# A change to a kernel

A Trainium2 kernel in raw Bass. Each change is traced through the code before it is run; then its result is given, and at the end why.

## The inputs

From the reference program:

~~~python
D_MODEL = 1024
BATCH = 1
SEQ = 1024
DEPTH = 2
DEC_BATCH = 8
DEC_SEQ = 4
PAST_LEN = 8192
PAGE_SIZE = 128
HEAD_DIM = 64
A_HEADS = 8
A_KV_HEADS = 2
CMP_LEN = 32
CMP_STRIDE = 16
CMP_HID = 128
SEL_BLOCK = 64
N_SEL = 16
SWA_WIN = 512
B_HEADS = 4
DILATIONS = ((128, 1), (512, 4), (2048, 16))
C_HEADS = 16
C_KV_HEADS = 4
NUM_BUCKETS = 32
MAX_DISTANCE = 2048
Q_BLOCK = 128
RMS_EPS = 1e-6
NEG = -1e30
TINY = 1e-30
FORCE = 1e9
N_EVEN = (DEPTH + 1) // 2
N_ODD = DEPTH // 2
A_WIDTH = A_HEADS * HEAD_DIM
B_WIDTH = B_HEADS * HEAD_DIM
C_WIDTH = C_HEADS * HEAD_DIM
KV_A = A_KV_HEADS * HEAD_DIM
KV_C = C_KV_HEADS * HEAD_DIM
BIAS_HEADS = A_HEADS + len(DILATIONS) * B_HEADS
EVEN_SIZES = (A_WIDTH, 2 * KV_A, 2 * KV_A, 2 * KV_A, 3 * A_HEADS, A_WIDTH) + (3 * B_WIDTH,) * len(DILATIONS) + (B_WIDTH,)
ODD_SIZES = (C_WIDTH, KV_C, KV_C, C_HEADS, C_WIDTH)
EVEN_IN = sum(EVEN_SIZES)
ODD_IN = sum(ODD_SIZES)
F32 = jnp.float32
kernel_name = 'nsa_dilated_fox_hybrid_step'
def setup_inputs(seed: int = 0) -> dict:
    key = jax.random.key(seed)
    keys = iter(jax.random.split(key, 32))
    n_pages = PAST_LEN // PAGE_SIZE
    n_pool = (5 * DEC_BATCH * n_pages + 3) // 4
    def nrm(shape, scale=1.0):
        return scale * jax.random.normal(next(keys), shape, F32)
    page_table = jax.random.permutation(next(keys), n_pool)[:DEC_BATCH * n_pages].reshape(DEC_BATCH, n_pages).astype(jnp.int32)
    return {
        'x_prompt': nrm((BATCH, SEQ, D_MODEL)),
        'x_sample': nrm((DEC_BATCH, DEC_SEQ, D_MODEL)),
        'cache_nsa': nrm((N_EVEN, n_pool, PAGE_SIZE, 4, A_KV_HEADS, HEAD_DIM)),
        'cache_nsa_win': nrm((N_EVEN, DEC_BATCH, min(SWA_WIN, PAST_LEN), 2, A_KV_HEADS, HEAD_DIM)),
        'cache_dil_w128': nrm((N_EVEN, DEC_BATCH, min(DILATIONS[0][0], PAST_LEN), 2, B_HEADS, HEAD_DIM)),
        'cache_dil_w512': nrm((N_EVEN, DEC_BATCH, min(DILATIONS[1][0], PAST_LEN), 2, B_HEADS, HEAD_DIM)),
        'cache_dil_w2048': nrm((N_EVEN, DEC_BATCH, min(DILATIONS[2][0], PAST_LEN), 2, B_HEADS, HEAD_DIM)),
        'cache_fox': nrm((N_ODD, n_pool, PAGE_SIZE, 2, C_KV_HEADS, HEAD_DIM)),
        'cache_fox_logf': jax.nn.log_sigmoid(2.0 + nrm((N_ODD, n_pool, PAGE_SIZE, C_HEADS))),
        'page_table': page_table,
        'rel_bias': nrm((NUM_BUCKETS, BIAS_HEADS), 0.5),
        'norm_e': 1.0 + nrm((N_EVEN, D_MODEL), 0.05),
        'w_in_e': nrm((N_EVEN, D_MODEL, EVEN_IN), D_MODEL ** -0.5),
        'cmp_pe': nrm((N_EVEN, 2, CMP_LEN, HEAD_DIM), 0.1),
        'cmp_w1': nrm((N_EVEN, 2, CMP_LEN * HEAD_DIM, CMP_HID), (CMP_LEN * HEAD_DIM) ** -0.5),
        'cmp_w2': nrm((N_EVEN, 2, CMP_HID, HEAD_DIM), CMP_HID ** -0.5),
        'w_out_e': nrm((N_EVEN, A_WIDTH + B_WIDTH, D_MODEL), (A_WIDTH + B_WIDTH) ** -0.5),
        'norm_o': 1.0 + nrm((N_ODD, D_MODEL), 0.05),
        'w_in_o': nrm((N_ODD, D_MODEL, ODD_IN), D_MODEL ** -0.5),
        'b_f': 2.0 + nrm((N_ODD, C_HEADS), 0.1),
        'w_out_o': nrm((N_ODD, C_WIDTH, D_MODEL), C_WIDTH ** -0.5),
        'norm_f': 1.0 + nrm((D_MODEL,), 0.05),
    }
def setup_inputs(seed=0):
    import zlib
    import numpy as np
    out = dict(_drawn_inputs(seed))
    spreads = {}
    factors = {'cache_nsa': 3.221, 'cmp_pe': 4.245}
    for name, (base, spread) in spreads.items():
        noise = np.random.default_rng([zlib.crc32(name.encode()), seed]).standard_normal(out[name].shape)
        drawn = base * np.exp(spread * noise) if base else spread * noise
        out[name] = jnp.asarray(drawn.astype(out[name].dtype))
    for name, factor in factors.items():
        out[name] = (out[name] * factor).astype(out[name].dtype)
    return out
~~~

## The kernel

This version passes the check below. Parts that the changes do not touch are left out, as marked.

~~~python
import math
from contextlib import ExitStack, contextmanager
import numpy as np
import concourse.bass as bass
from concourse import mybir
F32 = mybir.dt.float32
ALU = mybir.AluOpType
ACT = mybir.ActivationFunctionType
AX = mybir.AxisListType
ds = bass.ds
D_MODEL = 1024
SEQ = 1024
DEC_BATCH = 8
# ... lines 14 to 21 left out
CMP_LEN, CMP_STRIDE, CMP_HID = 32, 16, 128
# ... lines 23 to 28 left out
N_ALL = SEQ + N_TOK
TILES = SEQ // 128
BIAS_HEADS = A_HEADS + 3 * B_HEADS
N_PAGES = PAST // PAGE
# ... lines 33 to 40 left out
CMP_OUT = [(8 * N_PAGES - 1), (SEQ // CMP_STRIDE - 1)]
# ... lines 42 to 123 left out
    for src, dst in ((E.cache_nsa_win, E.o_win_sample), (E.cache_dil_w128, E.o_dil0_sample), (E.cache_dil_w512, E.o_dil1_sample),
                     (E.cache_dil_w2048, E.o_dil2_sample)):
# ... lines 126 to 139 left out
def project(nc, E, name, sources, gain, weights, out, width, chunks, tail, with_chunk=None, beside=None):
    KT = D_MODEL // 128
    XS, WS = 4, 3
    cuts = [(c * width, width) for c in range(chunks)] + ([(chunks * width, tail)] if tail else [])
    NC = len(cuts)
    NT = TILES + 1
    size = lambda t: 128 if t < TILES else N_TOK
    with ExitStack() as s:
        sb = lambda n, sh, d=F32: s.enter_context(nc.sbuf_tensor(f"{name}_{n}", sh, d))
        sem = s.enter_context(signals(nc, name))
        PS = E.PS
        xT = sb("xT", [128, KT, N_ALL])
# ... lines 152 to 158 left out
        (sumsq, mean, root, normed, turned, xt_done, prod, evac, g_in, junk) = map(sem, (
            "sumsq", "mean", "root", "normed", "turned", "xt_done", "prod", "evac", "g_in", "junk"))
        x_in = [sem(f"x_in{i}") for i in range(XS)]
        w_in = [sem(f"w_in{i}") for i in range(WS)]
        stored = [sem(f"stored{t}") for t in range(NT)]
# ... lines 164 to 169 left out
        with nc.Block() as block:
# ... lines 171 to 226 left out
                def hold(signal, value_):
                    if value_ > 0:
                        dve.wait_ge(signal, value_)
                        dve.sem_inc(junk, 1)
# ... lines 231 to 267 left out
            def _(pe):
                def hold(signal, value_):
                    if value_ > 0:
                        pe.wait_ge(signal, value_)
                        pe.sem_inc(junk, 1)
                def turn(i):
                    n = size(i)
                    hold(normed, i + 1)
                    hold(xt_done, i)
                    for k in range(KT):
                        last = nc.tensor.transpose(PS[:, k * n:(k + 1) * n], xn[0:n, i % 2, k * 128:(k + 1) * 128], E.ident[0:n, 0:n])
                    last.then_inc(turned, 1)
# ... lines 280 to 301 left out
class Gates:
    NP = DEC_BATCH // 2
    STEPS = 9
    CHUNK, NT = FC // 368, TILES + 1
# ... lines 306 to 315 left out
        self.nc, self.E, self.junk = nc, E, junk
        self.table = sb("table", [128, self.NP], mybir.dt.int32)
        self.after, self.after2 = sb("after", [128, 128]), sb("after2", [128, 128])
# ... lines 319 to 325 left out
        nc, E = self.nc, self.E
# ... lines 327 to 359 left out
        nc, E = self.nc, self.E
        w, x = job // self.STEPS, job % self.STEPS
        def hold(signal, value_):
            if value_ > 0:
                pe.wait_ge(signal, value_)
                pe.sem_inc(self.junk, 1)
# ... lines 366 to 404 left out
        V, E = self.nc.vector, self.E
        w, x = job // self.STEPS, job % self.STEPS
        def hold(signal, value_):
            if value_ > 0:
                dve.wait_ge(signal, value_)
                dve.sem_inc(self.junk, 1)
# ... lines 411 to 458 left out
        V = self.nc.vector
# ... lines 460 to 463 left out
        nc, E = self.nc, self.E
# ... lines 465 to 483 left out
        self.nc, self.E, self.junk = nc, E, junk
# ... lines 485 to 490 left out
        E = self.E
        pool.dma_start(self.oh[:], E.c_oh_rows).then_inc(self.oh_in, 16)
        pool.dma_start(self.ohc[:], E.c_oh_cmp_p[:, 0:60]).then_inc(self.ohc_in, 16)
        at = 0
        for k, _, nh in self.KINDS:
# ... lines 496 to 506 left out
        nc, E = self.nc, self.E
        def hold(signal, value_):
            if value_ > 0:
                pe.wait_ge(signal, value_)
                pe.sem_inc(self.junk, 1)
# ... lines 512 to 527 left out
        V, E = self.nc.vector, self.E
# ... lines 529 to 537 left out
        elif job in (19, 23):
# ... lines 539 to 545 left out
def prompt_pairs(nc, E, name, pairs):
    NPAIR = len(pairs)
    with ExitStack() as s:
        sb = lambda n, sh: s.enter_context(nc.sbuf_tensor(f"{name}_{n}", sh, F32))
        sem = s.enter_context(signals(nc, name))
        PS = E.PS
# ... lines 552 to 558 left out
        S = sb("S", [128, 4, 2, 1024])
# ... lines 560 to 565 left out
        (score, s_free, limit, prob, turned, value, oT_ok, fin_mm, fin_ok, stored, junk, prep_mm, prep_ok, masked, rd_ok) = map(sem, (
            "score", "s_free", "limit", "prob", "turned", "value", "oT_ok", "fin_mm", "fin_ok", "stored", "junk", "prep_mm", "prep_ok",
            "masked", "rd_ok"))
        copied = [sem("copied0"), sem("copied1")]
# ... lines 570 to 576 left out
        units, unit_at = [], []
# ... lines 578 to 629 left out
        with nc.Block() as block:
# ... lines 631 to 704 left out
            def _(pe):
# ... lines 706 to 711 left out
                def hold(signal, value_):
                    if fresh(signal, value_):
                        pe.wait_ge(signal, value_)
                        pe.sem_inc(junk, 1)
# ... lines 716 to 757 left out
                def turn(i):
                    p, n = steps[i]
                    kw = KW[p]
                    at = -1
                    for g, _, places in groups(i):
                        hold(copied[g % 2], g // 2)
                        for x, (h, j) in enumerate(places):
                            if h != at:
                                wait(prob, 2 * i + h + 1)
                                at = h
                            last = nc.tensor.transpose(t_at(g, kw, 128 * x, 128 * x + 128), S[:, i % 4, h, j * kw:j * kw + kw], E.ident[:])
                        last.then_inc(turned, 1)
# ... lines 770 to 787 left out
                def finish(p, half):
                    bank6()
                    done["fin"] += 1
                    wait(oT_ok, 2 * p + half + 1)
                    for i in range(4):
                        last = nc.tensor.transpose(PS[:, PREP + 128 * i:PREP + 128 * i + 128], oT[:, half, 128 * i:128 * i + 128], E.ident[:])
                    last.then_inc(fin_mm, 1)
# ... lines 795 to 816 left out
            def _(dve):
# ... lines 818 to 824 left out
                def hold(signal, value_):
                    if fresh(signal, value_):
                        dve.wait_ge(signal, value_)
                        dve.sem_inc(junk, 1)
# ... lines 829 to 831 left out
                def limits(i):
# ... lines 833 to 873 left out
                    for x in range(parts - 1):
                        V.tensor_tensor(m, m, m2[:, x].unsqueeze(2), ALU.max)
                        dve.drain()
                    V.tensor_scalar(st[:, i % 4].unsqueeze(2), m, -1.0, -0.1 * NEG, ALU.mult, ALU.min).then_inc(limit, 1)
                def copies(i):
                    p, n = steps[i]
                    for g, x, places in groups(i):
                        if g % 2:
                            dve.wait_ge(turned, g + 1)
                            n = 128 * len(places)
                            V.tensor_copy(pT[0:KW[p], i % 2, 128 * x:128 * x + n], t_at(g, KW[p], 0, n)).then_inc(copied[1], 1)
                def finish(p, half):
                    u = p % 2
                    x = o[:, u, 4 * half:4 * half + 4]
                    hold(fin_mm, 2 * p + half + 1)
                    V.tensor_scalar(rd[:], x[:, :, :, HD + 1], TINY, None, ALU.max)
                    dve.drain()
                    V.reciprocal(rd[:], rd[:])
                    dve.drain()
                    V.tensor_tensor(x[:, :, :, 0:HD], PS[:, PREP:PREP + 512].rearrange("p (n h d) -> p n h d", n=4, h=2),
                                    rd[:].unsqueeze(3).to_broadcast([128, 4, 2, HD]), ALU.mult).then_inc(fin_ok, 1)
                for i in range(3):
                    limits(i)
                for i, (p, n) in enumerate(steps):
                    copies(i)
                    if i + 3 < len(steps):
                        limits(i + 3)
                    if n == 6:
                        finish(p, 0)
                    if p and n == 2:
                        finish(p - 1, 1)
                finish(NPAIR - 1, 1)
            @block.scalar
            def _(act):
                def prepare(p, j):
                    kind, x = preps[p][j]
                    u = p % 2
                    if kind == "f" and p >= 2:
                        act.wait_ge(s_free, unit_at[TILES * (p - 1)])
                        act.sem_inc(junk, 1)
                    act.wait_ge(prep_mm, prep_at[p] + j + 1)
                    if kind == "q":
                        nc.scalar.activation(qT[:, u, 512 * x:512 * x + 512], PS[:, PREP:PREP + 512], ACT.Copy, scale=SCALE).then_inc(prep_ok, 1)
                    elif kind == "k":
# ... lines 918 to 922 left out
                def probs(i):
                    p, n = steps[i]
                    act.wait_ge(limit, i + 1)
                    for h in range(2):
                        x = S[:, i % 4, h, 0:length[i]]
                        nc.scalar.activation(x, x, ACT.Exp, bias=st[:, i % 4, h:h + 1], accum_out=o[:, p % 2, n, h, HD + 1:HD + 2]).then_inc(prob, 1)
                def copies(i):
                    p, n = steps[i]
                    for g, x, places in groups(i):
                        if g % 2 == 0:
                            act.wait_ge(turned, g + 1)
                            n = 128 * len(places)
                            nc.scalar.activation(pT[0:KW[p], i % 2, 128 * x:128 * x + n], t_at(g, KW[p], 0, n), ACT.Copy).then_inc(copied[0], 1)
                def half_out(p, half):
                    if p:
                        act.wait_ge(fin_mm, 2 * p + half - 1)
                        act.sem_inc(junk, 1)
                    act.wait_ge(value, 2 * p + half + 1)
                    nc.scalar.activation(oT[:, half], PS[:, OUT:OUT + 512], ACT.Copy).then_inc(oT_ok, 1)
# ... lines 942 to 945 left out
                for i, (p, n) in enumerate(steps):
                    early, late = prep_slots(p + 1, n)
                    copies(i)
# ... lines 949 to 952 left out
                    if n == 4:
                        half_out(p, 0)
                    if p and n == 0:
                        half_out(p - 1, 1)
                    for j in late:
                        prepare(p + 1, j)
# ... lines 959 to 989 stand in the diff
        zero_out = sem("zero_out")
# ... lines 991 to 1001 stand in the diff
            u, q = source[n]
# ... lines 1003 to 1009 stand in the diff
            else:
                at = 32 * h + 8 * q
                _, pages = nc.values_load_multi_w_load_instructions(E.page_table[b:b + 1, at:at + 8], engines=(eng.engine,),
                                                                    min_val=0, max_val=N_POOL - 1,
                                                                    skip_runtime_bounds_check_because="the page table names pages of the pool")
                for i in range(8):
# ... lines 1016 to 1038 stand in the diff
                    for u in range(NU):
                        if n in (first_group[min(u + 3, NU)] + 3, first_group[min(u + 3, NU)] + 4):
                            store(sp, u)
                for u in range(NU - 3, NU):
# ... lines 1043 to 1056 stand in the diff
            def _(pe):
                def hold(signal, value_):
# ... lines 1059 to 1068 stand in the diff
                        hold(copied[l], k - 1)
                    for l in range(2):
                        for i in range(4):
# ... lines 1072 to 1126 stand in the diff
                def hold(signal, value_):
# ... lines 1128 to 1215 stand in the diff
    OUTS = (E.OA[0], E.OA[2], E.OB[1], E.OB[2], E.OB[0])
    BK = (None, None, 1, 2, 0)
    kind = lambda x: KINDS[x // 2]
    keys_of = lambda x: 512 if x < 4 else 128
    heads = lambda x: 8 if x < 4 else 4
    width = lambda x: 128 if x < 4 else 256
    groups_of = lambda x: 2 if kind(x) in ("b1", "b2") else 1
    first_group = [4 * sum(groups_of(y) for y in range(x)) for x in range(NX + 1)]
    n_loads = lambda x: 2 if kind(x) == "cmp" else 1
    fills = lambda x, n: sum(n_loads(y) for y in range(n % KS, x + 1, KS))
    with ExitStack() as s:
        sb = lambda n, sh: s.enter_context(nc.sbuf_tensor(f"{name}_{n}", sh, F32))
        sem = s.enter_context(signals(nc, name))
        PS = E.PS
        kv = sb("kv", [128, KS, 4, 2048])
# ... lines 1231 to 1241 left out
        (ra_in, rw_in, rb_in, ohc_in, ohw_in, ohb_in, c_in, zeroed, paired, tabs_ok, rows_mm, q_ok, tab_mm, tab_ok, sn_mm, sn_ok, junk) = map(sem, (
            "ra_in", "rw_in", "rb_in", "ohc_in", "ohw_in", "ohb_in", "c_in", "zeroed", "paired", "tabs_ok", "rows_mm", "q_ok", "tab_mm",
            "tab_ok", "sn_mm", "sn_ok", "junk"))
        (turned, scored, s_free, maxed, expd, pt_mm, pt_ok, valued, fin, imp_mm, a_ok, sum_mm, ranked, picked) = map(sem, (
            "turned", "scored", "s_free", "maxed", "expd", "pt_mm", "pt_ok", "valued", "fin", "imp_mm", "a_ok", "sum_mm", "ranked", "picked"))
        tcopied, stored = ([sem(f"{n}{i}") for i in range(2)] for n in ("tcopied", "stored"))
        kv_in = [[sem(f"kv_in{n}_{j}") for j in range(4)] for n in range(KS)]
        caches = {"b0": E.cache_dil_w128, "b1": E.cache_dil_w512, "b2": E.cache_dil_w2048}
        def load(eng, x, j):
# ... lines 1251 to 1254 left out
            if k == "cmp":
                eng.dma_start(t[:, 0:512], E.kc_s[b].rearrange("(p i) w -> p (i w)", p=128)).then_inc(signal, 16)
                eng.dma_start(t[:, 512:1024], E.vc_s[b].rearrange("(p i) w -> p (i w)", p=128)).then_inc(signal, 16)
            elif k == "win":
                eng.dma_start(t[:, 0:1024], E.cache_nsa_win[0, b].rearrange("(p i) x g d -> p (i x g d)", p=128)).then_inc(signal, 16)
            elif k == "b0":
# ... lines 1261 to 1271 left out
        with ExitStack() as s2:
# ... lines 1273 to 1276 left out
            with nc.Block() as block:
# ... lines 1278 to 1286 left out
                def _(pool):
                    nc.gpsimd.memset(qa[:], 0.0)
                    nc.gpsimd.memset(qb[:], 0.0)
                    nc.gpsimd.memset(qt[:], 0.0).then_inc(zeroed, 1)
# ... lines 1291 to 1293 left out
                    nc.gpsimd.memset(pTm[:], 0.0).then_inc(zeroed, 1)
# ... lines 1295 to 1304 left out
                    def hold(signal, value_):
                        pe.wait_ge(signal, value_)
                        pe.sem_inc(junk, 1)
# ... lines 1308 to 1348 left out
                def _(dve):
                    V = nc.vector
                    def hold(signal, value_):
                        dve.wait_ge(signal, value_)
                        dve.sem_inc(junk, 1)
# ... lines 1354 to 1366 left out
                    for g in range(2):
# ... lines 1368 to 1370 left out
                        for k in range(3):
                            for p in range(2):
                                n = 128 + 32 * (2 * k + p)
                                src, c = PS[d, n:n + 32].rearrange("d (b t) -> d b t", t=4), 8 * p + 4 * g
# ... lines 1375 to 1392 left out
        S = sb("S", [128, 2, NN + 512])
        pT = sb("pT", [128, 2, 512])
        def evict(eng, x, js, e):
            G = groups_of(x)
            for j in js:
                for p in range(G):
                    n = first_group[x] + j * G + p
                    if n % 2 == e:
# ... lines 1401 to 1405 left out
                        dst, ps = kT[:, x % 2, j, 512 * p:512 * p + w], PS[:, 512 * e:512 * e + w]
                        last = nc.vector.tensor_copy(dst, ps) if e else nc.scalar.activation(dst, ps, ACT.Copy)
                        last.then_inc(tcopied[e], 1)
        with nc.Block() as block:
# ... lines 1410 to 1440 left out
                def hold(signal, value_):
                    if fresh(signal, value_):
                        pe.wait_ge(signal, value_)
                        pe.sem_inc(junk, 1)
# ... lines 1445 to 1528 left out
            def _(dve):
                V = nc.vector
                def hold(signal, value_):
                    if value_ > 0:
                        dve.wait_ge(signal, value_)
                        dve.sem_inc(junk, 1)
                def limits(x):
# ... lines 1536 to 1538 left out
                    bias = table[:, x // 2] if x < 4 else table_b[:, BK[x // 2]]
# ... lines 1540 to 1564 left out
                def finish(x):
                    e, H, at = x % 2, width(x) // 64, 3072 + 512 * (x % 2)
                    hold(valued, x + 1)
                    dve.drain()
                    last = V.tensor_scalar(o[:, e, 0:HD], PS[:, at:at + HD], rg[:, e, 0:1], None, ALU.mult)
                    for h in range(1, H):
                        dve.drain()
                        last = V.scalar_tensor_tensor(o[:, e, 0:HD], PS[:, at + 64 * h:at + 64 * h + 64], rg[:, e, h:h + 1], o[:, e, 0:HD], ALU.mult, ALU.add)
                    last.then_inc(fin, 1)
                    if kind(x) == "cmp":
                        hold(imp_mm, x + 1)
                        V.tensor_scalar(A[:, x, :], PS[:, 2560:2689], rd[:, e:e + 1], None, ALU.mult).then_inc(a_ok, 1)
# ... lines 1577 to 1627 left out
def paged_attention(nc, E, name, src, q0, P, new_kv, pages_of, column, out, fox, PG, US):
# ... lines 1629 to 1638 left out
    with ExitStack() as s:
        sb = lambda n, sh: s.enter_context(nc.sbuf_tensor(f"{name}_{n}", sh, F32))
        sem = s.enter_context(signals(nc, name))
        PS = E.PS
        kv = sb("kv", [128, US, PG, 2 * W])
        kT = sb("kT", [128, P, 4, KW])
        S = sb("S", [128, 2, P, KW])
# ... lines 1646 to 1662 left out
        (valued, turned, scored, s_free, maxed, expd, pt_mm, pt_ok, o_ok, m1, t1, m2, t2, m3, m4, m5, combined, fin, junk, zeroed) = map(sem, (
            "valued", "turned", "scored", "s_free", "maxed", "expd", "pt_mm", "pt_ok", "o_ok", "m1", "t1", "m2", "t2", "m3", "m4", "m5",
            "combined", "fin", "junk", "zeroed"))
        tcopied, stored, dec_in = ([sem(f"{n}{i}") for i in range(2)] for n in ("tcopied", "stored", "dec_in"))
# ... lines 1667 to 1728 left out
                    def hold(signal, value_):
                        pe.wait_ge(signal, value_)
                        pe.sem_inc(junk, 1)
# ... lines 1732 to 1778 left out
                    def hold(signal, value_):
                        dve.wait_ge(signal, value_)
                        dve.sem_inc(junk, 1)
# ... lines 1782 to 1855 left out
        def t_bank(n):
            at = (0, 512, 2560)[n % 3]
            return PS[:, at:at + 512]
        def evict(eng, r, j, e):
            n = 4 * r + j
            if n % 2 == e:
                eng.wait_ge(turned, n + 1)
                dst, ps = kT[:, :, j, :], t_bank(n).rearrange("k (p n) -> k p n", p=P)
# ... lines 1864 to 1867 left out
        with nc.Block() as block:
# ... lines 1869 to 1881 left out
            def _(pe):
# ... lines 1883 to 1888 left out
                def hold(signal, value_):
                    if fresh(signal, value_):
                        pe.wait_ge(signal, value_)
                        pe.sem_inc(junk, 1)
# ... lines 1893 to 1895 left out
                def turn(r, j):
                    n = 4 * r + j
                    hold(kv_in[n % US], 16 * PG * (n // US + 1))
                    if n >= 3:
                        wait(tcopied[(n - 3) % 2], (n - 3) // 2 + 1)
                    for p in range(P):
                        for i in range(PG):
                            at = KW * p + 128 * i
                            last = nc.tensor.transpose(t_bank(n)[:, at:at + 128], kv[:, n % US, i, p * 128:p * 128 + 128], E.ident[:])
                    last.then_inc(turned, 1)
# ... lines 1906 to 1979 left out
                def hold(signal, value_):
                    if fresh(signal, value_):
                        dve.wait_ge(signal, value_)
                        dve.sem_inc(junk, 1)
# ... lines 1984 to 2110 left out
def mix(nc, E, name, even, weights, x_of, out_of, gain):
    KT = weights.shape[0] // 128
    WZ = KT * 128
    NT = TILES + 1
    IN = 4
    size = lambda i: 128 if i < TILES else N_TOK
    with ExitStack() as s:
        sb = lambda n, sh: s.enter_context(nc.sbuf_tensor(f"{name}_{n}", sh, F32))
        sem = s.enter_context(signals(nc, name))
        PS = E.PS
# ... lines 2121 to 2138 left out
        (g_in, tanh_ok, wsub, wexp, weight, part_b, mixed_ok, turned, mT_ok, prod, y_ok, sumsq, mean, root, normed, silu_ok, junk) = map(sem, (
            "g_in", "tanh_ok", "wsub", "wexp", "weight", "part_b", "mixed_ok", "turned", "mT_ok", "prod", "y_ok", "sumsq", "mean", "root",
            "normed", "silu_ok", "junk"))
        loaded = [sem(f"loaded{i}") for i in range(IN)]
        stored = [sem(f"stored{i}") for i in range(2)]
        w_in = [sem(f"w_in{k}") for k in range(KT)]
# ... lines 2145 to 2284 left out
                def hold(signal, value_):
                    dve.wait_ge(signal, value_)
                    dve.sem_inc(junk, 1)
# ... lines 2288 to 2364 left out
                def hold(signal, value_):
                    if value_ > 0:
                        pe.wait_ge(signal, value_)
                        pe.sem_inc(junk, 1)
                def turn(i):
                    n = size(i)
                    hold(mixed_ok, i + 1)
                    if even:
                        hold(part_b, 4 * (i + 1))
                    hold(mT_ok, i - 1)
                    for k in range(KT):
                        at = 1024 * (i % 2) + k * 128
                        last = nc.tensor.transpose(PS[:, at:at + n], mixed[0:n, i % 2, k * 128:k * 128 + 128], E.ident[0:n, 0:n])
                    last.then_inc(turned, 1)
# ... lines 2379 to 2397 left out
def load_constants(nc, E, s):
    sb = lambda n, sh: s.enter_context(nc.sbuf_tensor(n, sh, F32))
    E.PS = s.enter_context(nc.psum_tensor("PS", [128, 4096], F32))
    E.ident, E.flip, E.causal, E.same_half = (sb(n, [128, 128]) for n in ("ident", "flip", "causal", "same_half"))
    E.tabx = sb("tabx", [33, BIAS_HEADS])
    E.ones = sb("ones", [128, 128])
    E.halves = sb("halves", [2, 128])
    E.spread = sb("spread", [8, 128])
    E.group_of = sb("group_of", [64, 4])
    E.half_of = sb("half_of", [64, 4])
    E.c_all = sb("c_all", [128, TILES, C_HEADS])
    cin, table = s.enter_context(nc.semaphore("constants_in")), s.enter_context(nc.semaphore("table_in"))
    E.states = s.enter_context(nc.semaphore("states"))
# ... lines 2411 to 2426 left out
    E.HE, E.HO = dram("HE", (N_ALL, EVEN_IN)), dram("HO", (N_ALL, ODD_IN))
    E.rows = dram("bias_rows", (29, 1152))
    E.cmp_rows = dram("cmp_rows", (8, 128, 120))
    E.kc_p, E.vc_p = dram("kc_p", (CMP_OUT[1] + 1, 128)), dram("vc_p", (CMP_OUT[1] + 1, 128))
    E.kc_s, E.vc_s = dram("kc_s", (DEC_BATCH, CMP_OUT[0] + 1, 128)), dram("vc_s", (DEC_BATCH, CMP_OUT[0] + 1, 128))
    E.decay = dram("decay", (DEC_BATCH, C_HEADS, PAST))
    E.new_bias = dram("new_bias", (N_TOK, C_HEADS * 4))
    E.neg_c = dram("neg_c", (C_HEADS, SEQ))
    E.OA = [dram(f"OA{i}", (N_ALL, A_HEADS * OW)) for i in range(3)]
    E.OB = [dram(f"OB{i}", (N_ALL, B_HEADS * OW)) for i in range(3)]
    E.OC = dram("OC", (N_ALL, C_HEADS * OW))
    E.select = dram("select", (DEC_BATCH, 8, 2 * N_PAGES))
    E.H1 = dram("H1", (N_ALL, D_MODEL))
def pair(kind, src, q, k, v, out, o, bias, first, kv, shared, order=1):
# ... lines 2441 to 2443 left out
    for name, kind, k0, v0, out, bias, first in (("cmp", "cmp", 0, 0, E.OA[0], 0, lambda n: n),
                                                 ("win", "rows", KWIN, VWIN, E.OA[2], 0, lambda n: max(0, n - 4)),
                                                 ("sel", "rows", KSEL, VSEL, E.OA[1], 8, lambda n: 0)):
# ... lines 2447 to 2450 left out
        at = B0 + 768 * g
# ... lines 2452 to 2497 left out
    E, arrays = Env(), {}
# ... lines 2499 to 2501 left out
        E.__dict__[name] = nc.dram_tensor(f"in_{name}", a.shape, mybir.dt.from_np(a.dtype), kind="ExternalInput").ap()
# ... lines 2503 to 2511 left out
~~~

## The check

Each version is built for the chip and then run in the instruction-level simulator with its race detector on. The run must end, and the outputs must be finite and agree with the reference within bounds. A version can fail by a data race, a semaphore race, a deadlock, NaN or inf, wrong values, a read of memory that it has not written, or a refusal by the build. The simulator fills memory that was never written with NaN and refuses most reads of bytes that still belong to an earlier tile.

## Change 1, to the kernel above

~~~diff
--- before.py
+++ after.py
@@ -959,31 +959,38 @@
                 half_out(NPAIR - 1, 1)
 def compress(nc, E, name):
     SLOTS = 6
-    units = [(None, 0, 1, CMP_OUT[1])] + [(b, h, 4, 255 + h) for b in range(DEC_BATCH) for h in range(2)]
+    units = [(None, 0, 1, 32)] + [(b, h, 4, 128) for b in range(DEC_BATCH) for h in range(2)]
     NU = len(units)
+    NX = 2 * NU
+    rounds_of = lambda u: units[u][2] if u < NU else 0
     first_group = [sum(x[2] for x in units[:u]) for u in range(NU + 1)]
     source = [(u, q) for u in range(NU) for q in range(units[u][2])]
     n_dma = [4 if units[u][0] is None else 8 for u, q in source]
     landed = lambda n: 16 * sum(n_dma[x] for x in range(n + 1) if x % SLOTS == n % SLOTS)
-    chunks = lambda u: 64 * units[u][2]
-    start = lambda u: 0 if units[u][1] else 1
+    turn_no = lambda u, kv, q: 2 * first_group[u] + kv * units[u][2] + q
+    all_turns = lambda x: turn_no(x // 2, x % 2, units[x // 2][2])
+    ODD, EVEN = 0, 1
+    PE_AT = 32
     pages_of = E.cache_nsa[0].rearrange("n p x g d -> n p (x g d)")
     with ExitStack() as s:
         sb = lambda n, sh: s.enter_context(nc.sbuf_tensor(f"{name}_{n}", sh, F32))
         sem = s.enter_context(signals(nc, name))
         PS = E.PS
         pairs = sb("pairs", [128, SLOTS, 4, 2, 256])
-        xT = sb("xT", [128, 2, 2, 2, 8, 257])
-        w1 = sb("w1", [128, 2, 16, CMP_HID])
+        xT = sb("xT", [128, 2, 2, 2, 2, 8, 128])
+        xd = sb("xd", [128, 2, 2, 2, 8, 128])
+        w1 = sb("w1", [128, 2, 3, 8, CMP_HID])
         w2 = sb("w2", [CMP_HID, 2, HD])
-        pe_rows, pe_T = sb("pe_rows", [32, 128]), sb("pe_T", [128, 32])
-        pb, hb = sb("pb", [128, 2]), sb("hb", [128, 2])
-        th, xb = sb("th", [128, 2, 2, 256]), sb("xb", [128, 2, 2, 256])
-        hid = sb("hid", [128, 2, 2, 256])
+        pe_rows = sb("pe_rows", [32, 128])
+        pb = sb("pb", [128, 2])
+        both = sb("both", [128, 2, 2, 2, 129])
+        th, xb = sb("th", [128, 2, 2, 2, 128]), sb("xb", [128, 2, 2, 2, 128])
+        hid = sb("hid", [128, 2, 2, 2, 128])
         res = sb("res", [128, 2, 2, 2, 128])
         zero = sb("zero", [DEC_BATCH, 128])
-        (w_in, w2_in, pe_in, ready, setup, turned, hidden, tanh_ok, x_ok, silu, out_mm, made, junk, zeroed) = map(sem, (
-            "w_in", "w2_in", "pe_in", "ready", "setup", "turned", "hidden", "tanh_ok", "x_ok", "silu", "out_mm", "made", "junk", "zeroed"))
+        (w_in, w2_in, pe_in, ready, setup, turned, hidden, tanh_ok, x_ok, silu, out_mm, made, junk, zeroed, diff_ok, both_mm, both_ok, pb_ok) = map(sem, (
+            "w_in", "w2_in", "pe_in", "ready", "setup", "turned", "hidden", "tanh_ok", "x_ok", "silu", "out_mm", "made", "junk", "zeroed",
+            "diff_ok", "both_mm", "both_ok", "pb_ok"))
         copied = [sem(f"copied{l}") for l in range(2)]
         p_in = [sem(f"p_in{x}") for x in range(SLOTS)]
         stored = [sem(f"stored{x}") for x in range(2)]
@@ -991,11 +998,11 @@
         def t_bank(k, l):
             return 1024 * (k % 2) + 512 * l
         def copy_turned(eng, u, q, kv, l):
-            k = 2 * (first_group[u] + q) + kv
+            k = turn_no(u, kv, q)
             eng.wait_ge(turned, k + 1)
             for g in range(2):
-                dst = xT[64 * l:64 * l + 64, u % 2, kv, g, :, 1 + 64 * q:65 + 64 * q]
-                x = PS[64 * g:64 * g + 64, t_bank(k, l):t_bank(k, l) + 512].rearrange("p (n l) -> p l n", l=8)
+                dst = xT[64 * l:64 * l + 64, u % 2, kv, g, :, :, 32 * q:32 * q + 32].rearrange("p e l n -> p l e n")
+                x = PS[64 * g:64 * g + 64, t_bank(k, l):t_bank(k, l) + 512].rearrange("p (n e l) -> p l e n", e=2, l=8)
                 last = nc.vector.tensor_copy(dst, x) if l else nc.scalar.activation(dst, x, ACT.Copy)
             last.then_inc(copied[l], 1)
         def load(eng, n):
@@ -1003,7 +1010,8 @@
             b, h = units[u][0], units[u][1]
             x = n % SLOTS
             if n >= SLOTS:
-                eng.wait_ge(turned, 2 * (n - SLOTS) + 2)
+                v, r = source[n - SLOTS]
+                eng.wait_ge(turned, turn_no(v, 1, r) + 1)
             if b is None:
                 for i in range(4):
                     eng.dma_start(pairs[:, x, i], E.HE[256 * i:256 * i + 256, KCMP:KCMP + 256].rearrange("(p l) w -> p l w", l=2)).then_inc(p_in[x], 16)
@@ -1016,23 +1024,26 @@
                     eng.dma_start(pairs[64 * (i % 2):64 * (i % 2) + 64, x, i // 2],
                                   pages_of[ds(pages[i], 1), :, 0:256].rearrange("x (p l) w -> (x p) l w", l=2)).then_inc(p_in[x], 16)
         def store(eng, u):
-            b, h, _, NK = units[u]
+            b, h, _, n = units[u]
             for kv in range(2):
                 eng.wait_ge(made, 2 * u + kv + 1)
-                dst = (E.kc_p, E.vc_p)[kv] if b is None else (E.kc_s, E.vc_s)[kv][b]
-                at = 255 * h
-                for i in range(2):
-                    n = min(128, NK - 128 * i)
-                    if n > 0:
-                        eng.dma_start(dst[at + 128 * i:at + 128 * i + n], res[0:n, u % 2, kv, i]).then_inc(stored[u % 2], 16)
-        def hidden_ps(x, w):
-            v = PS[:, 2048 + 512 * (x % 2):2560 + 512 * (x % 2)].rearrange("p (g n) -> p g n", g=2)
-            return v[:, :, 0:w]
+                dst = ((E.kc_p, E.vc_p)[kv] if b is None else (E.kc_s, E.vc_s)[kv][b]).rearrange("(i two) w -> i two w", two=2)
+                at = 128 * h
+                eng.dma_start(dst[at:at + n, 0], res[0:n, u % 2, kv, EVEN]).then_inc(stored[u % 2], 16)
+                a = 0 if h else 1
+                eng.dma_start(dst[at - 1 + a:at - 1 + n, 1], res[a:n, u % 2, kv, ODD]).then_inc(stored[u % 2], 16)
+        def hidden_ps(x):
+            return PS[:, 2048 + 512 * (x % 2):2560 + 512 * (x % 2)].rearrange("p (w g n) -> p w g n", w=2, g=2)
+        def both_ps(x):
+            at = 3072 + 512 * (x % 2) + 256
+            return PS[:, at:at + 256].rearrange("p (g n) -> p g n", g=2)
         with nc.Block() as block:
             @block.sync
             def _(sp):
-                sp.dma_start(w1[:], E.cmp_w1[0].rearrange("k (c p) h -> p k c h", p=128)).then_inc(w_in, 16)
                 sp.dma_start(pe_rows[:], E.cmp_pe[0].rearrange("k (c l) d -> (k c) (l d)", l=2)).then_inc(pe_in, 16)
+                for k in range(2):
+                    for f in range(2):
+                        sp.dma_start(w1[:, k, 2 * f], E.cmp_w1[0, k, 1024 * f:1024 * f + 1024].rearrange("(c p) h -> p c h", p=128)).then_inc(w_in, 16)
                 for n in range(0, len(source), 2):
                     if n:
                         load(sp, n)
@@ -1043,14 +1054,14 @@
                     store(sp, u)
                 sp.wait_ge(zero_out, 32)
                 for x in range(2):
-                    sp.wait_ge(stored[x], sum(32 if units[u][0] is None else 64 for u in range(NU) if u % 2 == x))
+                    sp.wait_ge(stored[x], sum(64 for u in range(NU) if u % 2 == x))
             @block.gpsimd
             def _(pool):
                 nc.gpsimd.memset(zero[:], 0.0).then_inc(zeroed, 1)
                 pool.wait_ge(zeroed, 1)
                 for o in (E.kc_s, E.vc_s):
                     pool.dma_start(o[:, CMP_OUT[0]], zero[:]).then_inc(zero_out, 16)
-                pool.wait_ge(w_in, 16)
+                pool.wait_ge(w_in, 64)
                 for n in range(1, len(source), 2):
                     load(pool, n)
             @block.tensor
@@ -1059,10 +1070,9 @@
                     if value_ > 0:
                         pe.wait_ge(signal, value_)
                         pe.sem_inc(junk, 1)
-                def turn(u, j):
-                    q, kv = j // 2, j % 2
+                def turn(u, kv, q):
                     n = first_group[u] + q
-                    k = 2 * n + kv
+                    k = turn_no(u, kv, q)
                     if kv == 0:
                         hold(p_in[n % SLOTS], landed(n))
                     for l in range(2):
@@ -1072,55 +1082,52 @@
                             at = t_bank(k, l) + 128 * i
                             last = nc.tensor.transpose(PS[:, at:at + 128], pairs[:, n % SLOTS, i, l, kv * 128:kv * 128 + 128], E.ident[:])
                     last.then_inc(turned, 1)
-                def out_layer(u, kv):
-                    x = 2 * u + kv
-                    NK = units[u][3]
+                def out_layer(x):
+                    u, kv = x // 2, x % 2
+                    n = units[u][3]
                     hold(silu, x + 1)
                     hold(made, x - 1)
-                    for i in range(2):
-                        n = min(128, NK - 128 * i)
+                    for w in range(2):
                         for g in range(2):
-                            if n > 0:
-                                at = 3072 + 512 * kv + 128 * i + 64 * g
-                                last = nc.tensor.matmul(PS[0:n, at:at + 64], hid[:, kv, g, 128 * i:128 * i + n], w2[:, kv, :], start=True, stop=True)
+                            at = 3072 + 512 * kv + 128 * w + 64 * g
+                            last = nc.tensor.matmul(PS[0:n, at:at + 64], hid[:, kv, w, g, 0:n], w2[:, kv, :], start=True, stop=True)
                     last.then_inc(out_mm, 1)
-                def hidden_layers(u):
-                    NK = units[u][3]
-                    a = start(u)
-                    after = {8 * j + 1: j for j in range(2 * units[u + 1][2])} if u + 1 < NU else {}
-                    for kv in range(2):
-                        x = 2 * u + kv
-                        for l in range(2):
-                            hold(copied[l], 2 * first_group[u + 1] - 1 + kv)
-                        hold(tanh_ok, x - 1)
-                        hold(x_ok, x - 1)
-                        for g in range(2):
-                            for c in range(16):
-                                at = a + c // 8
-                                last = nc.tensor.matmul(hidden_ps(x, NK)[:, g], w1[:, kv, c, :], xT[:, u % 2, kv, g, c % 8, at:at + NK],
-                                                        start=(c == 0), stop=(c == 15))
-                                if g == 1 and c == 15:
-                                    last.then_inc(hidden, 1)
-                                j = after.get(32 * kv + 16 * g + c)
-                                if j is not None:
-                                    turn(u + 1, j)
-                            if g == 0 and x:
-                                out_layer((x - 1) // 2, (x - 1) % 2)
+                def hidden_layer(x):
+                    u, kv = x // 2, x % 2
+                    n = units[u][3]
+                    m = n if u else PE_AT + 1
+                    turns = {6 * q + 2: q for q in range(rounds_of(u + 1))}
+                    for l in range(2):
+                        hold(copied[l], all_turns(x))
+                    hold(both_ok, x - 1)
+                    for c in range(24):
+                        f, l = c // 8, c % 8
+                        if c == 8:
+                            hold(diff_ok, x + 1)
+                            hold(x_ok, x - 1)
+                        if f == 0:
+                            dst, weight, src = both_ps(x)[:, :, 0:n], 1, xT[:, u % 2, kv, :, ODD, l, 0:n]
+                        elif f == 1:
+                            dst, weight, src = hidden_ps(x)[:, EVEN, :, 0:m], 0, xd[:, kv, EVEN, :, l, 0:m]
+                        else:
+                            dst, weight, src = hidden_ps(x)[:, ODD, :, 0:m], 2, xd[:, kv, ODD, :, l, 0:m]
+                        last = nc.tensor.matmul(dst, w1[:, kv, weight, l, :], src, start=(l == 0), stop=(l == 7))
+                        if c == 7:
+                            last.then_inc(both_mm, 1)
+                        if c == 23:
+                            last.then_inc(hidden, 1)
+                        if c in turns:
+                            turn(u + 1, kv, turns[c])
+                        if c == 15 and x:
+                            out_layer(x - 1)
                 pe.wait_ge(pe_in, 16)
                 nc.tensor.transpose(PS[:, 2048:2080], pe_rows[:], E.ident[0:32, 0:32]).then_inc(setup, 1)
-                turn(0, 0)
-                turn(0, 1)
-                hold(w_in, 16)
+                turn(0, 0, 0)
+                turn(0, 1, 0)
                 hold(ready, 1)
-                for kv in range(2):
-                    for c in range(16):
-                        last = nc.tensor.matmul(PS[:, 3072 + 512 * kv:3073 + 512 * kv], w1[:, kv, c, :],
-                                                pe_T[:, kv * 16 + c:kv * 16 + c + 1], start=(c == 0), stop=(c == 15))
-                last.then_inc(setup, 1)
-                hold(ready, 2)
-                for u in range(NU):
-                    hidden_layers(u)
-                out_layer(NU - 1, 1)
+                for x in range(NX):
+                    hidden_layer(x)
+                out_layer(NX - 1)
             @block.vector
             def _(dve):
                 V = nc.vector
@@ -1128,88 +1135,125 @@
                     if value_ > 0:
                         dve.wait_ge(signal, value_)
                         dve.sem_inc(junk, 1)
-                def finish(x):
+                def even_differences(x):
                     u, kv = x // 2, x % 2
-                    NK = units[u][3]
-                    if x >= 0:
-                        hold(tanh_ok, x + 1)
-                        V.tensor_scalar(xb[:, kv, :, 0:NK], hidden_ps(x, NK), pb[:, kv:kv + 1], None, ALU.add).then_inc(x_ok, 1)
-                        hold(out_mm, x - 1)
+                    n = units[u][3]
+                    hold(copied[0], all_turns(x))
+                    hold(hidden, x - 1)
+                    dve.drain()
+                    V.tensor_tensor(xd[:, kv, EVEN, :, :, 0:n], xT[:, u % 2, kv, :, EVEN, :, 0:n], xT[:, u % 2, kv, :, ODD, :, 0:n], ALU.subtract)
+                def odd_differences(x):
+                    u, kv = x // 2, x % 2
+                    h, n = units[u][1], units[u][3]
+                    if h:
+                        V.tensor_tensor(xd[:, kv, ODD, :, :, 0:1], xT[:, u % 2, kv, :, EVEN, :, 0:1], xT[:, 1 - u % 2, kv, :, ODD, :, 127:128], ALU.subtract)
+                    V.tensor_tensor(xd[:, kv, ODD, :, :, 1:n], xT[:, u % 2, kv, :, EVEN, :, 1:n], xT[:, u % 2, kv, :, ODD, :, 0:n - 1], ALU.subtract).then_inc(diff_ok, 1)
+                def join(x):
+                    u, kv = x // 2, x % 2
+                    n = units[u][3]
+                    hold(hidden, x + 1)
+                    if u == 0:
+                        V.tensor_copy(pb[:, kv:kv + 1], hidden_ps(x)[:, EVEN, 0, PE_AT:PE_AT + 1])
                         dve.drain()
-                        V.scalar_tensor_tensor(hid[:, kv, :, 0:NK], th[:, kv, :, 0:NK], 1.0, xb[:, kv, :, 0:NK], ALU.add, ALU.mult).then_inc(silu, 1)
+                        V.tensor_tensor(pb[:, kv:kv + 1], pb[:, kv:kv + 1], hidden_ps(x)[:, ODD, 0, PE_AT:PE_AT + 1], ALU.add).then_inc(pb_ok, 1)
+                    hold(both_ok, x + 1)
+                    v = both[:, u % 2, kv]
+                    shifted = bass.AP(v.tensor, v.offset, [v.ap[0], [1, 2], [129, 2], [1, n]])
+                    V.tensor_tensor(xb[:, kv, :, :, 0:n], hidden_ps(x)[:, :, :, 0:n], shifted, ALU.add).then_inc(x_ok, 1)
+                def activate(x):
+                    u, kv = x // 2, x % 2
+                    n = units[u][3]
+                    hold(tanh_ok, x + 1)
+                    hold(out_mm, x - 1)
+                    dve.drain()
+                    V.scalar_tensor_tensor(hid[:, kv, :, :, 0:n], th[:, kv, :, :, 0:n], 1.0, xb[:, kv, :, :, 0:n], ALU.add, ALU.mult).then_inc(silu, 1)
                 def leave(x):
                     u, kv = x // 2, x % 2
-                    NK = units[u][3]
+                    n = units[u][3]
                     if u >= 2 and kv == 0:
-                        hold(stored[u % 2], 16 * sum(2 if units[y][0] is None else 4 for y in range(u) if y % 2 == u % 2))
+                        hold(stored[u % 2], 64 * (u // 2))
                     hold(out_mm, x + 1)
-                    n = min(128, NK)
-                    m = NK - 128
                     at = 3072 + 512 * kv
-                    last = V.tensor_copy(res[0:n, u % 2, kv, 0], PS[0:n, at:at + 128])
-                    if m > 0:
-                        last = V.tensor_copy(res[0:m, u % 2, kv, 1], PS[0:m, at + 128:at + 256])
-                    last.then_inc(made, 1)
-                def copies(u, j):
-                    if j == 0 and units[u][1]:
-                        hold(copied[0], 2 * first_group[u])
-                        hold(turned, 2 * first_group[u] + 1)
-                        dve.drain()
-                        V.tensor_copy(xT[:, u % 2, :, :, :, 0:1], xT[:, 1 - u % 2, :, :, :, 256:257])
-                    copy_turned(dve, u, j // 2, j % 2, 1)
+                    V.tensor_copy(res[0:n, u % 2, kv].rearrange("p w n -> p (w n)"), PS[0:n, at:at + 256]).then_inc(made, 1)
+                def copies(u, kv, q):
+                    if q < rounds_of(u):
+                        copy_turned(dve, u, q, kv, 1)
+                V.memset(xd[:, :, ODD, :, :, 0:1], 0.0)
+                V.memset(both[:, :, :, :, 0:1], 0.0)
+                hold(setup, 1)
+                for kv in range(2):
+                    for half, w in ((0, EVEN), (1, ODD)):
+                        at = 2048 + 16 * kv + 8 * half
+                        V.tensor_copy(xd[:, kv, w, :, :, PE_AT], PS[:, at:at + 8].unsqueeze(1).to_broadcast([128, 2, 8]))
+                copies(0, 0, 0)
+                copies(0, 1, 0)
+                even_differences(0)
+                odd_differences(0)
                 hold(w2_in, 16)
-                hold(setup, 1)
-                V.tensor_copy(pe_T[:], PS[:, 2048:2080])
                 V.tensor_scalar(w2[:], w2[:], 0.5, None, ALU.mult)
-                dve.drain().then_inc(ready, 1)
-                copies(0, 0)
-                copies(0, 1)
-                hold(setup, 2)
-                for kv in range(2):
-                    V.tensor_copy(pb[:, kv:kv + 1], PS[:, 3072 + 512 * kv:3073 + 512 * kv])
-                dve.drain()
-                V.tensor_scalar(hb[:], pb[:], 0.5, None, ALU.mult)
-                dve.drain().then_inc(ready, 1)
-                for u in range(NU):
-                    last = u + 1 == NU
-                    J = 0 if last else 2 * units[u + 1][2]
-                    for kv in range(2):
-                        x = 2 * u + kv
-                        for j in range(4 * kv, 4 * kv + 4):
-                            if j < J:
-                                copies(u + 1, j)
-                            if j % 4 == 0 and x:
-                                finish(x - 1)
-                            if j % 4 == 2 and x:
-                                leave(x - 1)
-                finish(2 * NU - 1)
-                leave(2 * NU - 1)
+                hold(w_in, 64)
+                V.tensor_tensor(w1[:, :, 1], w1[:, :, 0], w1[:, :, 2], ALU.add).then_inc(ready, 1)
+                for x in range(NX):
+                    u, kv = x // 2, x % 2
+                    if x:
+                        join(x - 1)
+                    if x + 1 < NX:
+                        even_differences(x + 1)
+                    if x:
+                        activate(x - 1)
+                    copies(u + 1, kv, 0)
+                    if x + 1 < NX:
+                        odd_differences(x + 1)
+                    copies(u + 1, kv, 1)
+                    if x:
+                        leave(x - 1)
+                    copies(u + 1, kv, 2)
+                    copies(u + 1, kv, 3)
+                join(NX - 1)
+                activate(NX - 1)
+                leave(NX - 1)
             @block.scalar
             def _(act):
                 load(act, 0)
                 act.dma_start(w2[:], E.cmp_w2[0].rearrange("k h d -> h k d")).then_inc(w2_in, 16)
                 def curve(x):
                     u, kv = x // 2, x % 2
-                    NK = units[u][3]
+                    n = units[u][3]
                     if x >= 2:
                         act.wait_ge(silu, x - 1)
                         act.sem_inc(junk, 1)
-                    act.wait_ge(hidden, x + 1)
-                    nc.scalar.activation(th[:, kv, :, 0:NK], hidden_ps(x, NK), ACT.Tanh, bias=hb[:, kv:kv + 1], scale=0.5).then_inc(tanh_ok, 1)
-                copy_turned(act, 0, 0, 0, 0)
-                copy_turned(act, 0, 0, 1, 0)
-                act.wait_ge(ready, 2)
-                act.sem_inc(junk, 1)
-                for u in range(NU):
-                    J = 0 if u + 1 == NU else 2 * units[u + 1][2]
-                    for kv in range(2):
-                        x = 2 * u + kv
-                        for j in range(4 * kv, 4 * kv + 4):
-                            if j < J:
-                                copy_turned(act, u + 1, j // 2, j % 2, 0)
-                            if j % 4 == 0 and x:
-                                curve(x - 1)
-                curve(2 * NU - 1)
+                    act.wait_ge(x_ok, x + 1)
+                    nc.scalar.activation(th[:, kv, :, :, 0:n], xb[:, kv, :, :, 0:n], ACT.Tanh, scale=0.5).then_inc(tanh_ok, 1)
+                def take_both(x):
+                    u, kv = x // 2, x % 2
+                    h, n = units[u][1], units[u][3]
+                    if u == 0:
+                        act.wait_ge(pb_ok, kv + 1)
+                        act.sem_inc(junk, 1)
+                    if x >= 2:
+                        act.wait_ge(x_ok, x - 1)
+                        act.sem_inc(junk, 1)
+                    act.wait_ge(both_mm, x + 1)
+                    if u and not h:
+                        nc.scalar.activation(both[:, 1 - u % 2, kv, :, 0:1], both_ps(x)[:, :, n - 1:n], ACT.Identity, bias=pb[:, kv:kv + 1])
+                    nc.scalar.activation(both[:, u % 2, kv, :, 1:1 + n], both_ps(x)[:, :, 0:n], ACT.Identity, bias=pb[:, kv:kv + 1]).then_inc(both_ok, 1)
+                def copies(u, kv, q):
+                    if q < rounds_of(u):
+                        copy_turned(act, u, q, kv, 0)
+                copies(0, 0, 0)
+                copies(0, 1, 0)
+                for x in range(NX):
+                    u, kv = x // 2, x % 2
+                    if x:
+                        curve(x - 1)
+                    copies(u + 1, kv, 0)
+                    if u:
+                        take_both(x)
+                    for q in range(1, 4):
+                        copies(u + 1, kv, q)
+                    if not u:
+                        take_both(x)
+                curve(NX - 1)
 def small_attentions(nc, E, name):
     KS, NX, NN = 3, 10, 32
     KINDS = ("cmp", "win", "b1", "b2", "b0")
~~~

### Trace

1. The diff in order.
   - Unit sizes become 32 and 128. `turn_no` and `all_turns` number turns by unit, then kv, then q. `ODD, EVEN = 0, 1` and `PE_AT = 32` are new.
   - `xT` gains a parity dimension, `xd` and `both` are new, `w1` has three weights, and `th`, `xb`, `hid` gain a dimension.
   - The semaphores `diff_ok`, `both_mm`, `both_ok`, `pb_ok` are new.
   - `copy_turned` splits columns into `(n e l)`. `load` waits by the new turn number.
   - `store` writes even and odd rows separately. `hidden_ps` spans one bank. `both_ps` takes the upper half of banks 6 and 7.
   - Weight loads become four DMAs and the final `stored` sum changes.
   - PE runs 24 matmuls per job x. DVE forms differences, joins, activates and leaves. ACT runs `take_both` and `curve`.

2. Space. Per partition, `pairs` is 49152 bytes, `xT` 65536, `xd` 32768, `w1` 24576, `th`+`xb`+`hid` 12288, `both` 4128 and `res` 4096. `w2`, `pe_rows`, `zero` and `pb` add about 1.5 KiB, for a total near 194100. The printed constants add about 4 KiB. The Trainium skill's SBUF page gives about 208 KiB usable (212992 bytes), so over 14 KiB is left and no refusal shows.

3. Semaphore counts. Four weight DMAs of 16 give `w_in` 64, and both waiters use 64. Each unit stores two kv times two DMAs, so 64; `hold(stored[u % 2], 64 * (u // 2))` at u=2 is 64, which is unit 0 alone. At u=16 it is 512 for eight even units. The end sum gives 9*64 for parity 0 and 8*64 for parity 1. These agree.

4. Turn numbering. Unit 0 has turns 0 and 1. Unit 1 has kv 0 turns 2..5 and kv 1 turns 6..9. `all_turns(2)` = 6, `all_turns(3)` = 10. `turns` puts q=0..3 at c=2, 8, 14, 20 of the layer with the same kv, which is increasing order. ACT and DVE copy in that order. A load for source n waits for the kv 1 turn of source n-6, which is the last reader of its slot.

5. Does the start deadlock? PE turns 0 and 1, then waits `ready`. DVE waits `setup` (first transpose), copies, forms differences for x=0, waits weights, increments `ready`. Layer 0 needs `diff_ok` 1 and gets it. Its turn q=3 needs earlier copies, which DVE and ACT make in iteration 0. ACT then waits `pb_ok` 1, which `join(0)` gives after `hidden` 1, before that join waits `both_ok` 1. In a middle job x=5, PE at c=15 wants `silu` 5, from `activate(4)`, which needs `curve(4)` and `join(4)`; these need `hidden` 5 and `both_ok` 5. The chain ends in completed work. At x=33 no turns remain, and `out_layer(33)` follows `activate(33)`.

6. Unwritten bytes? `xd` column 32 of unit 0 is filled from the transposed positions, and m=33 reads exactly columns 0..32. `xd` ODD column 0 is memset for kv 0 and 1, as is `both` column 0. `w1` index 1 is the DVE sum, ordered by `ready`. For h=1 the earlier half's last column comes from the other `xT` half. `both` column 0 for h=1 is written by `take_both` with bias of that kv. No NaN source appears.

7. Position bias. `pe_rows` is transposed into columns `16*kv + c`; columns 0..7 go to EVEN with weight 0 and 8..15 to ODD with weight 2. `pb` adds the two products, so the bias is the first half plus the second half of the weights. Correct.

8. Now the algebra. Output j covers 32 tokens at stride 16: out_j = Wa·X_j + Wb·X_(j+1), X being 16-token blocks, Wa = `w1` index 0 (rows 0..1023), Wb = index 2. The kernel computes w=EVEN as Wa·`xd[EVEN]` plus S times `xT[ODD]` at the same i, with S = Wa+Wb. That equals Wa·`xT[EVEN]` + Wb·`xT[ODD]`. Since `dst[at:at + n, 0]` takes EVEN for row 2i, `xT[EVEN]` must hold X_(2i) and `xT[ODD]` X_(2i+1).

9. Which block does each hold? A transposed tile column is a token pair, and both loaders keep token order: page i lands at columns 64i..64i+63. `copy_turned` reads `"p (n e l) -> p l e n", e=2, l=8`, so column = 16n + 8e + l. At n=0, e=0 is columns 0..7, tokens 0..15, X_0; e=1 is columns 8..15, X_1. The destination `xT[..., :, :, 32*q:...].rearrange("p e l n -> p l e n")` keeps e unreversed. So index 0 holds X_(2i), and index 0 is named `ODD`.

10. Does anything swap it back? `xd[..., EVEN]` is `xT` index 1 minus index 0, i.e. X_1 - X_0 at i=0. Adding S·X_0 gives Wa·X_1 + Wb·X_0, while row 0 should be Wa·X_0 + Wb·X_1. For ODD at i=1 the difference is X_3 - X_0, with Wb, plus S·X_0: Wa·X_0 + Wb·X_3, stored at row 1, which should be Wa·X_1 + Wb·X_2. At h=1, i=0 the code uses the preceding half's index 0 column 127, X_254, where row 255 needs X_255. The `shifted` pattern gives w=0 the preceding column and w=1 the same column, fitting ODD=0 for outputs but not for `xT`. No printed line compensates, so every row of compressed keys and values is wrong.

11. PSUM banks. `both_ps(x+1)` shares its bank with `out_layer(x-1)`'s output, which DVE reads in `leave(x-1)`. Before its first eight matmuls, PE holds `copied[l]` and `both_ok` x only. The needed copies for x+1 come in earlier iterations than `leave(x-1)`, and turn q=3 in layer x needs only the copy of q=1, issued before that leave. So no wait orders this read against PE's write in the same bank, though bytes are disjoint. The Trainium skill's PSUM page says two engines in one bank and quadrant at once collide. Normally the leave starts at c=15, with nine matmul slots (c=15 has already run, then 16..23) and two turns' worth of work around it, so actual overlap is uncertain. It is a possible race.

12. Operand shapes. Differences use three free dimensions, the matmul output is at most 256 columns in one bank, and DVE reads one PSUM input per instruction in `join`. These are legal.

13. Weighing. The swapped block parity is certain on every schedule, finite, and reaches the compressed attention and block choice with large enlarged inputs. The bank overlap in step 11 depends on timing or on strict bank ordering, so it ranks second. The forecast is finite but wrong outputs.

Verdict before the run: it gives wrong values (chance of passing: 6 in 100).

### Result

The version failed with a data race.

~~~text
PsumBankConflict: PSUM bank conflict (core 0): PE WRITE(PS) and the earlier DVE READ(PS) both use PSUM bank 6, partitions 0-31, and nothing orders them: the earlier instruction is DVE instruction #169 and engine PE is only synchronized with DVE instructions through #168.
Prior Instruction I-9552 : DVE TensorCopy out=[dt.float32@cmp_res_set:[[1024, 32], [1, 256]]] in=[dt.float32@PS_set+3072:[[4096, 32], [1, 256]]]  update:S[cmp_made]++1
Current Instruction I-6577 :  PE Matmult out=[dt.float32@PS_set+3328:[[4096, 128], [1, 256]]] in=[dt.float32@cmp_xT_set+8192:[[16384, 128], [2048, 2], [1, 128]], dt.float32@cmp_w1_set+1024:[[6144, 128], [1, 128]]] start_tensor_calc=True stop_tensor_calc=False tile_size=(128, 128) tile_position=(0, 0) 
~~~

## Trying a fix

Step 11 found it: `Matmult` I-6577 is job 2's first, at 3328; `TensorCopy` I-9552, DVE #169, is `leave(0)` at 3072. PE's waits reach only #168. The repair is `hold(made, x - 1)` before `both_ps(x)`; steps 8 to 10's swapped `xT` parity is mended too.

~~~diff
--- before.py
+++ after.py
@@ -971,4 +971,5 @@
     all_turns = lambda x: turn_no(x // 2, x % 2, units[x // 2][2])
     ODD, EVEN = 0, 1
+    X_EVEN, X_ODD = 0, 1
     PE_AT = 32
     pages_of = E.cache_nsa[0].rearrange("n p x g d -> n p (x g d)")
@@ -1101,4 +1102,5 @@
                         hold(copied[l], all_turns(x))
                     hold(both_ok, x - 1)
+                    hold(made, x - 1)
                     for c in range(24):
                         f, l = c // 8, c % 8
@@ -1107,5 +1109,5 @@
                             hold(x_ok, x - 1)
                         if f == 0:
-                            dst, weight, src = both_ps(x)[:, :, 0:n], 1, xT[:, u % 2, kv, :, ODD, l, 0:n]
+                            dst, weight, src = both_ps(x)[:, :, 0:n], 1, xT[:, u % 2, kv, :, X_ODD, l, 0:n]
                         elif f == 1:
                             dst, weight, src = hidden_ps(x)[:, EVEN, :, 0:m], 0, xd[:, kv, EVEN, :, l, 0:m]
@@ -1142,11 +1144,11 @@
                     hold(hidden, x - 1)
                     dve.drain()
-                    V.tensor_tensor(xd[:, kv, EVEN, :, :, 0:n], xT[:, u % 2, kv, :, EVEN, :, 0:n], xT[:, u % 2, kv, :, ODD, :, 0:n], ALU.subtract)
+                    V.tensor_tensor(xd[:, kv, EVEN, :, :, 0:n], xT[:, u % 2, kv, :, X_EVEN, :, 0:n], xT[:, u % 2, kv, :, X_ODD, :, 0:n], ALU.subtract)
                 def odd_differences(x):
                     u, kv = x // 2, x % 2
                     h, n = units[u][1], units[u][3]
                     if h:
-                        V.tensor_tensor(xd[:, kv, ODD, :, :, 0:1], xT[:, u % 2, kv, :, EVEN, :, 0:1], xT[:, 1 - u % 2, kv, :, ODD, :, 127:128], ALU.subtract)
-                    V.tensor_tensor(xd[:, kv, ODD, :, :, 1:n], xT[:, u % 2, kv, :, EVEN, :, 1:n], xT[:, u % 2, kv, :, ODD, :, 0:n - 1], ALU.subtract).then_inc(diff_ok, 1)
+                        V.tensor_tensor(xd[:, kv, ODD, :, :, 0:1], xT[:, u % 2, kv, :, X_EVEN, :, 0:1], xT[:, 1 - u % 2, kv, :, X_ODD, :, 127:128], ALU.subtract)
+                    V.tensor_tensor(xd[:, kv, ODD, :, :, 1:n], xT[:, u % 2, kv, :, X_EVEN, :, 1:n], xT[:, u % 2, kv, :, X_ODD, :, 0:n - 1], ALU.subtract).then_inc(diff_ok, 1)
                 def join(x):
                     u, kv = x // 2, x % 2
~~~

`made` at x-1 means `leave(x - 2)` has read the bank. It needs only `out_layer(x - 2)`, issued in job x-1, so no cycle forms. It also puts `leave(x - 2)` before `take_both(x)`. With `X_EVEN` at index 0, row 2i becomes Wa·X_(2i) + Wb·X_(2i+1), and row 2i-1 likewise follows. No size or count changes. Another fault that the early stop hid is the remaining risk. Chance of passing: 83 in 100.

The patched version passed the check.

The run confirms that the patched version passes; it was not run on a chip. The added wait cures the race, and the parity hunk, not tested alone, stands on the algebra. "It needs only `out_layer(x - 2)`" is false: `leave` also holds `stored` when u >= 2 and kv is 0, still without a cycle. Given up is any overlap of `leave(x - 2)` with job x's first matmuls.

## Why change 1 failed

The deciding rule is in the message and the Trainium skill's PSUM page: guard by bank and quadrant, not by address. Before the change `out_layer` alone wrote these banks in the job loop, so its own `made` hold was enough. A run on the chip can go wrong whenever the two overlap, with `PSUM_COLLISION` and wrong reads; whether they would overlap there is not run.

The trace in hindsight. Step 13 went wrong. Step 11 had found the pair, then called it "a possible race" because "actual overlap is uncertain". The check asks for an ordering, not an overlap in time, and it meets the race at x=2, long before outputs are compared.

In step 11, eight matmuls (16..23) and one turn (c=20) come after c=15; its nine and two are reached only by counting c=15 and the turn at c=14, which have already run.

Steps 8 to 10 stand by the algebra: with `ODD, EVEN = 0, 1`, reading `xT` through those names swaps the blocks. The failing version has this second fault, though its wrong values are not run, as the race came first. In the patched version `X_EVEN, X_ODD = 0, 1` index `xT`, giving Wa·X_0 + Wb·X_1 for row 0.

To carry over. When a new access is placed in a PSUM bank and quadrant that another engine still reads or writes, find a wait before it that covers that engine's last earlier access there, by bank and quadrant and not by column. If none exists, rank it above a value fault found only at comparison.
